# A change to a kernel

A Trainium2 kernel in raw Bass. Each change is traced through the code before it is run; then its result is given, and at the end why.

## The inputs

From the reference program:

~~~python
D_MODEL = 1024
BATCH = 1
SEQ = 256
DEPTH = 2
HEAD_DIM = 64
HGRN_WIDTH = D_MODEL // 4
HGRN_HEADS = HGRN_WIDTH // HEAD_DIM
HGRN_KEY_DIM = HEAD_DIM
HGRN_VAL_DIM = HEAD_DIM
HGRN_KEY_WIDTH = HGRN_HEADS * HGRN_KEY_DIM
HGRN_CHUNK = 64
ATTN_WIDTH = 3 * D_MODEL // 8
ATTN_HEADS = ATTN_WIDTH // HEAD_DIM
DILATED_PAIRS = ((128, 1), (512, 4), (2048, 16))
ATTN_BLOCK = 128
NUM_BUCKETS = 32
MAX_DISTANCE = 2048
SSM_WIDTH = D_MODEL - HGRN_WIDTH - ATTN_WIDTH
SSM_HEADS = SSM_WIDTH // HEAD_DIM
SSM_GROUPS = 2
SSM_STATE = 128
SSM_CONV = 4
SSM_CHUNK = 64
SSM_CONV_CH = SSM_WIDTH + 2 * SSM_GROUPS * SSM_STATE
MIX_WIDTH = HGRN_WIDTH + ATTN_WIDTH + SSM_WIDTH
IN_SIZES = (HGRN_KEY_WIDTH, HGRN_KEY_WIDTH, HGRN_WIDTH, HGRN_WIDTH, ATTN_WIDTH, ATTN_WIDTH, ATTN_WIDTH, SSM_WIDTH, SSM_CONV_CH, SSM_HEADS)
IN_COLS = 2 * HGRN_KEY_WIDTH + 2 * HGRN_WIDTH + 3 * ATTN_WIDTH + SSM_WIDTH + SSM_CONV_CH + SSM_HEADS
PEER_HEADS = 8
PEER_NKEYS = 128
PEER_DKEY = 128
def setup_inputs(seed=0):
    out = dict(first_inputs(seed))
    for name, value in second_inputs(seed + 1).items():
        if name != "x":
            out[name + "_2"] = value
    return out
def setup_inputs(seed=0):
    import zlib
    import numpy as np
    out = dict(_drawn_inputs(seed))
    spreads = {}
    factors = {'hgrn_norm_w': 6.446,
     'q_norm_w': 8.0,
     'k_norm_w': 8.0,
     'rel_bias': 3.554,
     'ssm_d': 5.503,
     'ssm_norm_w': 3.073,
     'ffn_norm_w': 8.0,
     'peer_w_query': 2.682,
     'peer_sub_keys': 2.692,
     'peer_down': 2.978,
     'peer_up': 2.681,
     'norm_mix_2': 4.598,
     'norm_ffn_2': 2.954,
     'norm_final_2': 8.21,
     'rg_conv_b_2': 3.059,
     'rg_b_a_2': 29.031,
     'rg_b_x_2': 22.028,
     'nsa_b_gate_2': 64.0,
     'nsa_pe_k_2': 64.0,
     'nsa_pe_v_2': 64.0}
    for name, (base, spread) in spreads.items():
        noise = np.random.default_rng([zlib.crc32(name.encode()), seed]).standard_normal(out[name].shape)
        drawn = base * np.exp(spread * noise) if base else spread * noise
        out[name] = jnp.asarray(drawn.astype(out[name].dtype))
    for name, factor in factors.items():
        out[name] = (out[name] * factor).astype(out[name].dtype)
    return out
~~~

## The kernel

This version passes the check below. Parts that the changes do not touch are left out, as marked.

~~~python
from contextlib import ExitStack
import numpy as np
import concourse.bass as bass
from concourse import mybir
F32 = mybir.dt.float32
U32 = mybir.dt.uint32
U8 = mybir.dt.uint8
ALU = mybir.AluOpType
ACT = mybir.ActivationFunctionType
AX = mybir.AxisListType
P = 128
T = 256
TT = T // P
D = 1024
KD = D // P
DEPTH = 2
HD = 64
SLOT = KD * 512
SLOTS = 3
EPS = 1e-6
U_I, U_G, U_Q, U_K, U_V, U_Z = 0, 256, 512, 896, 1280, 1664
IN_ORDER = (0, 5, 6, 1, 2, 3, 4)
AH = 6
SH = 6
SG = 2
PH = 8
TOPK = 16
NKEYS = 128
HYBRID_BLOCKS = 11
NSA_BLOCKS = 9
RG_BLOCKS_N = 7
STEPS_MLP = 32
RING = 4
NEG = -1.0e30
NUM_BUCKETS = 32
MAX_DISTANCE = 2048
NH = 16
NG = 4
NC = 15
ROWS = 64 * 3 + 384 + 6
COLS = 8 + 8 + 28 + 7 + 1
DT_TOK = 152
GT0, GT1, GT2 = 192, 160, 152
HALF = NKEYS // 2
GROUP = 4
GROUPS = DT_TOK // GROUP
TILES0, TILES1, TILES2 = 64, 32, 8
TILES = TILES0 + TILES1 + TILES2
GBUF = 4
CUT = tuple(HALF + 3 + 31 * n // 20 for n in range(GROUPS))
LATE_TILES = range(HALF, NKEYS, 2)
ROUTE_ORDER = (1, 0)
ROUTE_TILES = (1, 1, 1, 1, 2, 2)
EARLY_PAIR_AT = (28, 31, 35, 39, 41, 43, 46, 49, 59, 62)
EXP_AT = (15, 54)
WIDE, NARROW = 4, 4
CANDS = WIDE * TOPK + (TOPK - WIDE) * NARROW
CHOICE_AT = 62
# ... lines 59 to 64 stand in the diff
    return SLOT_ORDER[section][b % SLOTS]
def loads_until(section, b):
# ... lines 67 to 72 stand in the diff
    return (i + 2 * layer) % RING
def gated_before(s):
    return GROUP * sum(c < s for c in CUT)
def parts(s):
    g = gated_before(s)
    return (g > 0) + (g < DT_TOK)
def kept(s):
    return 2 + sum(parts(i) for i in range(s + 1)) + sum(c < s - 1 for c in CUT)
def put_by(s):
    return kept(s) + (s - 1 in CUT)
class Chain:
    def __init__(self, eng, sem):
        self.eng, self.sem, self.n = eng, sem, 0
    def add(self, ins):
        self.n += 1
        ins.then_inc(self.sem, 1)
    def sync(self):
        self.eng.wait_ge(self.sem, self.n)
    def link(self, ins):
        self.add(ins)
        self.sync()
def program(nc, I, out):
    ctx = ExitStack()
    with ctx:
        def sb(n, s, d=F32):
            return ctx.enter_context(nc.sbuf_tensor(n, s, d))
        ring = sb("weight_ring", [P, SLOTS * SLOT])
        X = sb("residual", [P, TT, D])
        HT = sb("hidden_T", [P, KD, T])
        arena = sb("arena", [P, 32768])
        ident = sb("identity", [P, P])
        hmask = sb("level_masks", [P, 8, P], U8)
        causal = sb("causal_T", [P, P])
        anti = sb("anti_identity", [P, P])
        iota = sb("iota_row", [P, P])
        pcols = sb("column_params", [P, DEPTH, COLS])
        prows = sb("row_params", [P, DEPTH, ROWS])
        pdts = sb("dt_params", [SH, DEPTH, 4])
        rcol = sb("rg_params", [P, 80])
        lball = sb("lower_bounds", [P, DEPTH, 2])
        lbs = sb("lower_bound_now", [P, DEPTH, 2, 2])
        subks = sb("sub_keys_T", [P, DEPTH, NKEYS])
        stat = sb("statistics", [P, 256])
        zrow = sb("zeros", [P, T])
        fold = sb("fold_parts", [P, 64 + 32 + 32])
        pick8 = sb("pick_eight", [P, P])
        pack = sb("choice_pack", [P, 2, P])
        picked = sb("choice_by_pair", [P, 2, TILES])
        adot = sb("pair_dots", [P, 8])
        cpair = sb("pair_weights", [P, 8])
        bank = [ctx.enter_context(nc.psum_tensor(f"bank{i}", [P, 512], F32)) for i in range(8)]
        class Places:
            def __init__(self, at=0):
                self.at = at
            def __call__(self, *dims):
                n = int(np.prod(dims))
                v = arena[:, self.at:self.at + n]
                self.at += n
                assert self.at <= 32768, self.at
                if len(dims) == 1:
                    return v
                names = "abcde"[:len(dims)]
                return v.rearrange(f"p ({' '.join(names)}) -> p {' '.join(names)}",
                                   **{c: s for c, s in zip(names[1:], dims[1:])})
        at = Places()
        QC = at(512)
        U = at(TT, 2048)
        XC = at(7, T)
        DT = at(T)
        MIX = at(TT, D)
        TOEP = at(AH, T)
        QK, SQ = at(TT, 12, HD), at(TT, 12, HD)
        QKT = at(6, T)
        PR = at(AH, 384)
        PT = at(AH, 3, P)
        SHARED_AT = at.at
        GE, LC, reset, BC = at(512), at(512), at(512), at(512)
        EX_AT = at.at
        EX = at(8, 512)
        KEY_AT = at.at
        KEY = at(512)
        QL, KL = at(2, 512), at(2, 512)
        AD_AT = at.at
        AD = at(TT, 4, P)
        AX01 = at(4, P)
        OH, OS, GS = at(TT, 4, HD), at(TT, 4, HD), at(TT, 4, HD)
        sel = at(SH, P)
        at2 = Places(SHARED_AT)
        ones, dtv, cum, tmp1, tmp2, tmp3, tmp4 = (at2(T) for _ in range(7))
        assert at2.at <= EX_AT
        at2 = Places(EX_AT)
        XV, XA = at2(7, T), at2(7, T)
        assert at2.at <= KEY_AT
        at2 = Places(EX_AT)
        YS, YQ = at2(TT, 384), at2(TT, 384)
        assert at2.at <= EX_AT + 7 * T
# ... lines 169 to 171 left out
        assert at2.at <= AD_AT
# ... lines 173 to 177 left out
        XN = at4(TT, D)
        JUNK = at4(TT, D)
        HACT = arena[:, 0:NKEYS * DT_TOK].rearrange("p (n t) -> p n t", t=DT_TOK)
# ... lines 181 to 187 left out
        early_scores = at4(16, NKEYS)
        assert at4.at <= NKEYS * DT_TOK
        at4 = Places(NKEYS * DT_TOK)
        PAIR = at4(GBUF, 2 * D)
        ACC, GX = at4(3, D), at4(2, D)
        at4 = Places(NKEYS * DT_TOK)
        S1 = (early_scores, at4(16, NKEYS))
        EQ = (CAND[:, 1, :, :].rearrange("p h (i j) -> p h i j", j=16), S1[1].rearrange("p (h i) n -> p h (i n)", h=PH)
              .rearrange("p h (i j) -> p h i j", j=16))
        at4 = Places(NKEYS * DT_TOK + 2 * 2 * D)
        QT = at4(PH, T)
        at5 = Places(2 * TT * D)
        YG, RG_Y, XR, RG_R, RG_I, RG_T, RG_V, RG_A = (at5(KD, T) for _ in range(8))
        rt = at5(8, 8)
        at6 = Places(2 * TT * D)
# ... lines 203 to 211 left out
        OA = at6(TT, D)
# ... lines 213 to 215 left out
        assert at5.at <= 24576 and at6.at <= 24576
# ... lines 217 to 222 left out
        nrow = at6(48 + D)
        scratch = ring[:, 2 * SLOT:3 * SLOT]
# ... lines 225 to 245 left out
        stream_names = "step_loaded0 step_loaded1 step_loaded2 step_loaded3 step_used hidden_ready stream_added dve_chain".split()
        peer_names = (
            "gate_bent gate_exp_ready choice_ready choice_turned choice_T "
            "onehots_equal onehots_ready gates_product hidden_kept gated late_gated routing_done pack_ready "
# ... lines 250 to 252 left out
        late_names = (
            "rg_gates rg_gate_act rg_half rg_tanh rg_root_in rg_root rg_state "
            "cmp_hidden cmp_bias cmp_biased cmp_act cmp_out cmp_copied nsa_scores nsa_biased nsa_negmax nsa_probs "
            "nsa_turned nsa_PT nsa_product nsa_copied nsa_gates nsa_loaded final_out"
        ).split()
        names = front_names + stream_names + peer_names + mlp_names + late_names
        S = {n: ctx.enter_context(nc.semaphore(n)) for n in names}
        block_loaded = [ctx.enter_context(nc.semaphore(f"block_loaded{i}")) for i in range(SLOTS)]
        cols_loaded = ctx.enter_context(nc.semaphore("cols_loaded"))
        params_loaded = ctx.enter_context(nc.semaphore("params_loaded"))
        zeros_ready = ctx.enter_context(nc.semaphore("zeros_ready"))
        first_loaded = ctx.enter_context(nc.semaphore("first_loaded"))
        const_loaded = ctx.enter_context(nc.semaphore("const_loaded"))
        bias_product = ctx.enter_context(nc.semaphore("bias_product"))
        masks_ready = ctx.enter_context(nc.semaphore("masks_ready"))
        bounds_exp = ctx.enter_context(nc.semaphore("bounds_exp"))
        bounds_done = ctx.enter_context(nc.semaphore("bounds_done"))
        bias_ready = ctx.enter_context(nc.semaphore("bias_ready"))
        bias_stored = ctx.enter_context(nc.semaphore("bias_stored"))
        section_done = ctx.enter_context(nc.semaphore("section_done"))
        section_open = ctx.enter_context(nc.semaphore("section_open"))
        section_passed = ctx.enter_context(nc.semaphore("section_passed"))
        pack_moved = ctx.enter_context(nc.semaphore("pack_moved"))
        pair_loaded = [ctx.enter_context(nc.semaphore(f"pair_loaded{i}")) for i in range(GBUF)]
        out_stored = ctx.enter_context(nc.semaphore("out_stored"))
        toep_dram = nc.dram_tensor("distance_bias_scratch", (AH, 384), F32, kind="Internal").ap()
        block = ctx.enter_context(nc.Block())
        def section_end(eng, n):
            eng.drain().then_inc(section_done, 1)
            eng.wait_ge(section_open, n + 1)
            eng.sem_inc(section_passed, 1)
        @block.sync
        def _(sp):
            def block(n, b, load):
                s = slot_of(n, b)
                sp.dma_start(ring[:, s * SLOT:(s + 1) * SLOT], load(b)).then_inc(block_loaded[s], 16)
            def dense(n, load, loaded=SLOTS):
                for b in range(loaded, SECTION_BLOCKS[n]):
                    if b >= SLOTS:
                        sp.wait_ge(S["proj_done"], 2 * (b - SLOTS + 1) + 2 * (b == HYBRID_BLOCKS - 1))
                    block(n, b, load)
            def clear(group):
                for name in group:
                    sp.sem_clear(S[name])
            def mixer_loads():
                sp.dma_start(TOEP, bass.AP(tensor=toep_dram.tensor, offset=0, ap=[[1, P], [384, AH], [1, T]])).then_inc(
                    S["toeplitz_loaded"], 16)
                sp.dma_start(sel[0:SH, :, :], I["c_sel"]).then_inc(S["sel_loaded"], 16)
            def stream(n, steps, load, ahead=None):
                sp.wait_ge(S["proj_done"], 2 * SECTION_BLOCKS[n])
                for r in range(RING):
                    sp.dma_start(ring[:, r * 2048:(r + 1) * 2048], load(r)).then_inc(S[f"step_loaded{r}"], 16)
                if ahead:
                    sp.wait_ge(S["hidden_ready"], 1)
                    sp.wait_ge(S["hidden_act"], 1)
                    sp.wait_ge(S["hidden_gated"], 1)
                    clear(front_names)
                with sp.Fori(1, steps // RING) as it:
                    for r in range(RING):
                        sp.wait_ge(S["step_used"], it * RING + (r - RING + 1))
                        sp.dma_start(ring[:, r * 2048:(r + 1) * 2048], load(it * RING + r)).then_inc(
                            S[f"step_loaded{r}"], 16)
                if ahead:
# ... lines 316 to 343 stand in the diff
                sp.sem_inc(section_passed, 1)
                clear(group)
                sp.drain().then_inc(section_open, 1)
            hybrid_block = [lambda b: I["dense_h"][0, b], lambda b: I["dense_h"][1, b]]
            sp.dma_start(X[:], I["x"].rearrange("b (t p) d -> p (b t) d", p=P)).then_inc(first_loaded, 16)
            sp.dma_start(ident[:], I["c_ident"]).then_inc(first_loaded, 16)
            block(0, 0, hybrid_block[0])
            for dst, name in ((lball, "lower_bounds_in"), (arena[:, 30300:31324].rearrange("p (l t) -> p l t", t=P), "c_masks"),
                              (causal, "c_causal"), (anti, "c_anti"), (iota, "c_iota")):
                sp.dma_start(dst[:], I[name]).then_inc(const_loaded, 16)
            sp.dma_start(arena[0:NUM_BUCKETS + 1, 31600:31600 + AH], I["rel_bias_aug"]).then_inc(const_loaded, 16)
            sp.dma_start(arena[0:NUM_BUCKETS + 1, 31700:31700 + 384], I["c_bucket"]).then_inc(const_loaded, 16)
            block(0, 1, hybrid_block[0])
            block(0, 2, hybrid_block[0])
            sp.wait_ge(bias_ready, 1)
            sp.dma_start(toep_dram, arena[0:AH, 32200:32200 + 384]).then_inc(bias_stored, 16)
            sp.wait_ge(bias_stored, 16)
            rg_block = lambda b: I["dense_rg"][b]
# ... lines 362 to 372 stand in the diff
                src = I[name].partition_broadcast(P) if name == "rows_nsa" else I[name]
                sp.dma_start(dst, src).then_inc(S["nsa_loaded"], 16)
            dense(2, rg_block)
            stream(2, STEPS_MLP, lambda i: I["mlp"][0, i], nsa_block)
            section_clear(2, stream_names + mlp_names)
            dense(3, nsa_block)
            stream(3, STEPS_MLP, lambda i: I["mlp"][1, i])
            y = out["y"].rearrange("b (t p) d -> p (b t) d", p=P)
            for tt in range(TT):
                sp.wait_ge(S["final_out"], tt + 1)
                sp.dma_start(y[:, tt, :], XN[:, tt, :]).then_inc(out_stored, 16)
            sp.wait_ge(out_stored, 16 * TT)
        @block.tensor
        def _(pe):
            mm = nc.tensor.matmul
            section = [0]
            def turn(o, i, n=P):
                return nc.tensor.transpose(o, i, ident[0:n, 0:n])
            def norm(count):
                for _ in range(16):
                    mm(bank[1][:, 0:P], ident[:], ident[:], start=True, stop=True)
                for tt in range(TT):
                    pe.wait_ge(S["norm_scaled"], count * TT + tt + 1)
                    for kq in range(2):
                        for k in range(4):
                            last = turn(bank[tt * 2 + kq][:, k * P:(k + 1) * P],
                                        XN[:, tt, (kq * 4 + k) * P:(kq * 4 + k + 1) * P])
                        last.then_inc(S["norm_turned"], 1)
            def turn_rows(src, turned):
                for tt in range(TT):
                    for kq in range(2):
                        for k in range(4):
                            last = turn(bank[tt * 2 + kq][:, k * P:(k + 1) * P],
                                        src[:, tt, (kq * 4 + k) * P:(kq * 4 + k + 1) * P])
                        last.then_inc(turned, 1)
            def blk(b):
                s = slot_of(section[0], b)
                pe.wait_ge(block_loaded[s], 16 * loads_until(section[0], b))
                if b >= 2:
                    pe.wait_ge(S["proj_out_act"], b - 1)
                    pe.wait_ge(S["proj_out_dve"], b - 1)
                return ring[:, s * SLOT:(s + 1) * SLOT].rearrange("p (k n) -> p k n", k=KD)
            def rows(b, src, n=512, between={}):
                w = blk(b)
                for tt in range(TT):
                    for k in range(KD):
                        last = mm(bank[4 + 2 * (b % 2) + tt][:, 0:n], src[:, k, tt * P:(tt + 1) * P], w[:, k, 0:n],
                                  start=k == 0, stop=k == KD - 1)
                        if k < KD - 1 and (tt, k) in between:
                            between[tt, k]()
                    last.then_inc(S["proj_done"], 1)
            def out_rows(first):
                w = [blk(first), blk(first + 1)]
                for tt in range(TT):
                    for c in range(2):
                        for k in range(KD):
                            last = mm(bank[4 + 2 * ((first + c) % 2) + tt][:], HT[:, k, tt * P:(tt + 1) * P], w[c][:, k, :],
                                      start=k == 0, stop=k == KD - 1)
                        last.then_inc(S["proj_done"], 1)
            def out_halves(first, src, ready):
                w = [blk(first), blk(first + 1)]
                for k0 in (0, KD // 2):
# ... lines 435 to 453 left out
            def stream(steps):
                outs = [bank[4 + o] for o in range(4)]
                def up(i, r):
                    pe.wait_ge(S[f"step_loaded{r}"], i * (16 // RING) + 16 if isinstance(i, int) else i * 4 + 16)
                    for k in range(KD):
                        last = mm(bank[r % 2][:, 0:T], ring[:, r * 2048 + k * P:r * 2048 + (k + 1) * P], HT[:, k, :],
                                  start=k == 0, stop=k == KD - 1)
                    last.then_inc(S["hidden_ready"], 1)
                def down(i, r, first=False, final=False):
                    pe.wait_ge(S["hidden_gated"], i + (r + 1))
                    for o in range(4):
                        last = mm(outs[o][:], act_c[:, r, (o // 2) * P:(o // 2 + 1) * P],
                                  ring[:, r * 2048 + 1024 + (o % 2) * 512:r * 2048 + 1024 + (o % 2 + 1) * 512],
                                  start=first, stop=final)
                        if final or o == 3:
                            last.then_inc(S["step_used"], 1)
                up(0, 0)
                up(0, 1)
                for r in range(RING):
                    down(0, r, first=r == 0)
                    up(RING if r + 2 >= RING else 0, (r + 2) % RING)
                with pe.Fori(1, steps // RING - 1) as it:
                    for r in range(RING):
                        down(it * RING, r)
                        up(it * RING + (RING if r + 2 >= RING else 0), (r + 2) % RING)
                i = steps - RING
                for r in range(RING):
                    down(i, r, final=r == RING - 1)
                    if r + 2 < RING:
                        up(i, r + 2)
            pe.wait_ge(first_loaded, 32)
            def hybrid(l):
# ... lines 486 to 601 left out
                columns(2, tiles=3, small=SH, between={(1, 3): lambda: level(1), (2, 0): lambda: level(2), (2, 3): lambda: level(3),
                                                       (2, 6): lambda: level(4), (3, 2): lambda: level(5), (3, 5): lambda: level(6)})
                rows(3, HT, between={(0, 0): lambda: level(7), (0, 3): lambda: level(8)})
                rows(4, HT, between={(0, 1): hgrn_product, (0, 4): ssm_groups, (1, 6): ssm_small})
                rows(5, HT, between={(0, 4): ssm_rows})
                rows(6, HT, between={(0, 2): ssm_product, (1, 2): qk_turn})
                for h in range(4):
                    att_scores(h)
                att_turn(0)
                att_scores(4)
                att_turn(1)
                att_values(0)
                att_scores(5)
                for h in range(2, AH):
                    att_turn(h)
                    att_values(h - 1)
                att_values(AH - 1)
                pe.wait_ge(S["mix_part"], 4)
                turn_rows(MIX, S["mix_turned"])
                pe.wait_ge(S["mix_T"], 4)
                out_rows(7)
                norm(1)
                pe.wait_ge(S["norm_hidden"], 8)
                columns(9)
                columns(10)
                pe.wait_ge(S["proj_out_act"], 11)
                pe.wait_ge(S["proj_out_dve"], 11)
                pe.wait_ge(params_loaded, 80)
                for tt in ROUTE_ORDER:
                    for h in range(PH):
                        for c in range(2):
                            last = mm(bank[tt * 4 + h // 4 * 2 + c][:, (h % 4) * P:(h % 4 + 1) * P],
                                      QT[64 * c:64 * c + 64, h, tt * P:(tt + 1) * P], subk[64 * c:64 * c + 64, :],
                                      start=True, stop=True)
                            if h % 4 == 3:
                                last.then_inc(S["key_scores"], 1)
                pe.wait_ge(S["hidden_kept"], 2)
                for k in range(KD):
                    for rep in range(2):
                        mm(bank[4 + k // 4][64 * rep:64 * rep + 64, (k % 4) * P:(k % 4 + 1) * P], HT[:, k, GT0:T], ident[:],
                           start=True, stop=True)
                    for rep in range(4):
                        last = mm(bank[6 + k // 4][32 * rep:32 * rep + 32, (k % 4) * P:(k % 4 + 1) * P], HT[:, k, GT1:GT0], ident[:],
                                  start=True, stop=True)
                last.then_inc(S["pair_rows"], 1)
                peer(l)
            def peer(l):
                def hidden(s):
                    i, r = s // 2, buffer_of(l, s // 2)
                    pe.wait_ge(S[f"step_loaded{r}"], 16 * (i // RING + 1))
                    pe.wait_ge(S["hidden_kept"], kept(s - 3) if s >= 3 else 2)
                    w = ring[:, r * 2048 + (s % 2) * 1024:r * 2048 + (s % 2 + 1) * 1024]
                    for k in range(KD):
                        last = mm(bank[s % 3][:, 0:DT_TOK], w[:, k * P:(k + 1) * P], HT[:, k, 0:DT_TOK],
                                  start=k == 0, stop=k == KD - 1)
                    last.then_inc(S["hidden_ready"], 1)
                def gates(n):
                    pe.wait_ge(S["onehots_ready"], GROUP * (n + 1))
                    if n >= 5:
                        pe.wait_ge(S["gated"], n - 4)
                    for j in range(GROUP):
                        last = mm(bank[3 + n % 5][:, j * P:(j + 1) * P], OH1[:, n % 3, j, :], OH2[:, n % 3, j, :],
# ... lines 664 to 677 stand in the diff
                    hidden(s)
                pe.wait_ge(S["choice_ready"], 6)
                for w, src in enumerate((N1, N2, TS)):
                    turn(bank[3 + w][:, 0:P], src[:, 0, :, :].rearrange("p a b -> p (a b)"))
                    turn(bank[3 + w][:, P:DT_TOK], src[0:DT_TOK - P, 1, :, :].rearrange("p a b -> p (a b)"),
                         DT_TOK - P).then_inc(S["choice_turned"], 1)
                for s in range(CHOICE_AT, HALF):
                    hidden(s)
                for s in range(HALF, NKEYS):
                    hidden(s)
                    for n in range(GROUPS):
                        if CUT[n] == s:
                            gates(n)
                pe.wait_ge(S["gated"], GROUPS)
                pe.wait_ge(S["hidden_kept"], kept(CUT[-1] + 2))
                for s in range(NKEYS):
                    if s > CUT[0]:
                        pe.wait_ge(S["late_gated"], s - CUT[0])
                    back(s)
                    if s == LATE_ROWS_AT:
                        for k in range(KD):
                            last = mm(bank[2 + k // 4][0:TILES2, (k % 4) * P:(k % 4 + 1) * P], HT[:, k, GT2:GT1], ident[:],
                                      start=True, stop=True)
                        last.then_inc(S["pair_rows"], 1)
                    if s == LATE_ROWS_AT + 24:
                        pe.wait_ge(S["pair_rows"], 8)
# ... lines 704 to 710 stand in the diff
                    mm(bank[2 + q][GT0 - P:P, :], fold[:, 0:64], ACC[:, 0, q * 512:(q + 1) * 512], start=True, stop=True)
                    mm(bank[2 + q][GT1 - P:GT0 - P, :], fold[:, 64:96], ACC[:, 1, q * 512:(q + 1) * 512], start=True, stop=True)
                    mm(bank[2 + q][0:GT1 - P, :], fold[:, 96:128], ACC[:, 2, q * 512:(q + 1) * 512], start=True, stop=True)
                pe.wait_ge(S["down_copied"], 4)
                for k in range(KD):
                    last = turn(bank[k // 4][:, (k % 4) * P:(k % 4 + 1) * P], OT[:, k, 0:P])
                last.then_inc(S["back_turned"], 1)
                for k in range(KD):
                    last = turn(bank[2 + k // 4][0:DT_TOK - P, (k % 4) * P:(k % 4 + 1) * P], OT[:, k, P:DT_TOK])
                last.then_inc(S["back_turned"], 1)
            for l in range(DEPTH):
                section[0] = l
                hybrid(l)
                section_end(pe, l)
            section[0] = DEPTH
            norm(0)
            pe.wait_ge(S["norm_hidden"], 4)
            for b in range(3):
                columns(b)
            w = blk(3)
            for n in range(4):
                pe.wait_ge(S["conv_done"], n + 1)
                for j in range(2):
                    c = 2 * n + j
                    if c >= 4:
                        pe.wait_ge(S["rg_gate_act"], 2 * (c - 3))
                    for g in range(2):
                        for k in range(2):
                            last = mm(bank[c % 4][:, g * T:(g + 1) * T],
                                      w[:, 2 * n + k, g * 256 + j * P:g * 256 + (j + 1) * P], XR[:, 2 * n + k, :],
                                      start=k == 0, stop=k == 1)
                    last.then_inc(S["rg_gates"], 1)
            pe.wait_ge(S["rg_gates"], KD)
            pe.sem_inc(S["proj_done"], 2)
            columns(4)
            out_halves(5, RG_Y, S["rg_state"])
            norm(1)
            pe.wait_ge(S["norm_hidden"], 8)
            stream(STEPS_MLP)
            section_end(pe, DEPTH)
            section[0] = DEPTH + 1
            norm(0)
            pe.wait_ge(S["norm_hidden"], 4)
            for b in range(3):
                columns(b)
            for b in (3, 4):
                w = blk(b)
                for tt in range(TT):
                    for k in range(KD):
                        mm(bank[b - 3][:, tt * 256:(tt + 1) * 256], HT[:, k, tt * P:(tt + 1) * P], w[:, k, 256:512],
                           start=k == 0, stop=k == KD - 1)
                for g in range(NG):
                    for half in range(2):
                        for k in range(KD):
                            last = mm(bank[4 + 2 * (b % 2) + g // 2][64 * half:64 * half + 64, (g % 2) * T:(g % 2 + 1) * T],
                                      w[:, k, g * HD:(g + 1) * HD], HT[:, k, :], start=k == 0, stop=k == KD - 1)
                    if g % 2:
                        last.then_inc(S["proj_done"], 1)
            rows(5, HT, 48)
            blk(6)
            w1 = ring[:, 0:SLOT].rearrange("p (w r n) -> p w r n", w=2, r=32)
            pe.wait_ge(S["nsa_loaded"], 16 * 6)
# ... lines 773 to 848 left out
        def _(pool):
            for l in range(DEPTH):
# ... lines 851 to 855 left out
                for j in range(TILES):
# ... lines 857 to 868 left out
                    pool.indirect_dma_start(PAIR[:, j % GBUF, :], None, I["expert_rows"],
# ... lines 870 to 872 left out
            section_end(pool, DEPTH)
        @block.scalar
        def _(act):
# ... lines 876 to 889 left out
            act.dma_start(pcols[:], I["cols_h"].rearrange("l p c -> p l c")).then_inc(cols_loaded, 16)
            for l in range(DEPTH):
                act.dma_start(prows[:, l, :], I["rows_h"][l].partition_broadcast(P)).then_inc(params_loaded, 16)
            act.dma_start(pdts[:, :, 0:2], I["dts_h"].rearrange("l h c -> h l c")).then_inc(params_loaded, 16)
            act.dma_start(subks[:], I["subk_h"].rearrange("l p n -> p l n")).then_inc(params_loaded, 16)
            act.dma_start(rcol[:], I["cols_rg"]).then_inc(params_loaded, 16)
            act.wait_ge(first_loaded, 32)
            def hybrid(l):
# ... lines 898 to 974 left out
                def hidden(s):
                    g = gated_before(s)
                    act.wait_ge(S["hidden_ready"], s + 1)
                    if g:
                        if s - 3 > CUT[0]:
                            act.wait_ge(S["late_gated"], s - 3 - CUT[0])
# ... lines 981 to 983 left out
                def gates_ahead(n):
                    act.wait_ge(S["gated"], n + 1)
                    A(HACT[:, CUT[n] + 1:NKEYS, GROUP * n:GROUP * (n + 1)],
                      bank[3 + n % 5][:].rearrange("p (t n) -> p n t", t=GROUP)[:, CUT[n] + 1:NKEYS, :], ACT.Copy).then_inc(
# ... lines 988 to 1014 left out
                for s in range(HALF, NKEYS):
                    hidden(s)
                    for n in range(GROUPS):
                        if CUT[n] == s - 1:
# ... lines 1019 to 1021 left out
                    for n in range(3, GROUPS):
                        if CUT[n - 3] + 2 == s:
# ... lines 1024 to 1042 left out
            def stream_act(steps, func):
                with act.Fori(0, steps // RING) as it:
                    for r in range(RING):
                        act.wait_ge(S["hidden_ready"], it * RING + (r + 1))
                        A(act_g[:, r % 2, :], bank[r % 2][:, 0:T], func).then_inc(S["hidden_act"], 1)
            for l in range(DEPTH):
# ... lines 1049 to 1076 left out
            section_end(act, DEPTH)
# ... lines 1078 to 1118 left out
        def _(dve):
# ... lines 1120 to 1124 left out
            def norm_rows(count, tt, weights=None):
                dve.wait_ge(S["norm_squares"], TT * count + tt + 1)
                V.tensor_scalar(SST[:, 2 + tt:3 + tt], SST[:, tt:tt + 1], 1.0 / D, EPS, ALU.mult, ALU.add).then_inc(S["norm_mean"], 1)
# ... lines 1128 to 1174 left out
            def hybrid(l):
# ... lines 1176 to 1179 left out
                if l == 0:
# ... lines 1181 to 1187 left out
                    V.tensor_tensor(lball[:], lball[:], bc(lo.unsqueeze(1), [P, DEPTH, 2]), ALU.subtract).then_inc(bounds_done, 1)
# ... lines 1189 to 1420 left out
                def dot(j):
# ... lines 1422 to 1425 left out
                    rows = PAIR[:, j % GBUF, 0:D]
                    V.tensor_tensor_reduce(out=rows, in0=rows, in1=GX[:, group_of(j) % 2, :], scale=1.0, scalar=0.0, op0=ALU.mult, op1=ALU.add,
                                           accum_out=adot[:, j % 6:j % 6 + 1]).then_inc(S["pair_dot"], 1)
                def weigh(j):
                    dve.wait_ge(S["pair_weight"], j + 1)
                    rows, c = PAIR[:, j % GBUF, D:2 * D], cpair[:, j % 6:j % 6 + 1]
# ... lines 1432 to 1529 left out
                link(V.scalar_tensor_tensor(pack[:, 1, :], N1[:, 1, :, :].rearrange("p a b -> p (a b)"), float(NKEYS),
# ... lines 1531 to 1549 left out
                def keep(n):
                    c = CUT[n] + 1
                    dve.wait_ge(S["gates_product"], n + 1)
                    dve.wait_ge(S["hidden_kept"], kept(CUT[n]))
                    h = HACT[:, 0:c, GROUP * n:GROUP * (n + 1)]
                    V.tensor_tensor(h, h, bank[3 + n % 5][:].rearrange("p (t n) -> p n t", t=GROUP)[:, 0:c, :], ALU.mult).then_inc(
                        S["gated"], 1)
                def late(s):
                    g = gated_before(s)
                    dve.wait_ge(S["hidden_kept"], put_by(s))
                    V.tensor_tensor(HACT[:, s, 0:g], LATE[:, s % 3, 0:g], HACT[:, s, 0:g], ALU.mult).then_inc(S["late_gated"], 1)
# ... lines 1561 to 1565 left out
                for s in range(HALF, NKEYS):
                    if s > CUT[0]:
                        late(s)
                    for n in range(GROUPS):
                        if CUT[n] == s:
                            keep(n)
                            if n + 3 < GROUPS:
# ... lines 1573 to 1586 left out
            def stream_dve(steps, gated):
                with dve.Fori(0, steps // RING) as it:
                    for r in range(RING):
                        dve.wait_ge(S["hidden_act"], it * RING + (r + 1))
                        g = act_g[:, r % 2, :]
                        V.tensor_tensor(act_c[:, r, :], g, WT[:, bass.ds(it * RING + r, 1), :].rearrange("p a b -> p (a b)") if gated else g,
                                        ALU.mult).then_inc(S["hidden_gated"], 1)
                for o in range(4):
                    dve.wait_ge(S["step_used"], steps + o)
# ... lines 1596 to 1598 left out
            for l in range(DEPTH):
# ... lines 1600 to 1660 left out
            section_end(dve, DEPTH)
# ... lines 1662 to 1740 left out
            norm_added(7, ncol[:, 8:16])
            stream_dve(STEPS_MLP, False)
            for tt in range(TT):
                norm_rows(2, tt, nrow[:, 48:48 + D])
def t5_bucket(dist):
    exact = NUM_BUCKETS // 2
    d = np.maximum(dist, 1).astype(np.float32)
    large = exact + (np.log(d / exact) / np.log(MAX_DISTANCE / exact) * (NUM_BUCKETS - exact)).astype(np.int32)
    return np.where(dist < exact, dist, np.minimum(large, NUM_BUCKETS - 1)).astype(np.int32)
def constants():
    c = {}
    c["c_ident"] = np.eye(P, dtype=np.float32)
    c["c_anti"] = np.ascontiguousarray(np.eye(P, dtype=np.float32)[::-1])
    c["c_iota"] = np.tile(np.arange(P, dtype=np.float32), (P, 1))
    s, t = np.arange(P)[:, None], np.arange(P)[None, :]
    c["c_causal"] = (t >= s).astype(np.float32)
    masks = np.zeros((P, 8, P), np.float32)
    masks[:, 0] = s == t
    for lv in range(1, 8):
        b = 1 << (lv - 1)
        masks[:, lv] = (s // (2 * b) == t // (2 * b)) & ((s // b) % 2 == 0) & ((t // b) % 2 == 1)
    c["c_masks"] = masks
    sel = np.zeros((SH, SH, P), np.float32)
    for h in range(SH):
        sel[h, h] = 1.0
    c["c_sel"] = sel
    dist = T - 1 - np.arange(384)
    ok = np.maximum(dist, 0)
    times = sum(((ok % dil == 0) & (ok <= 128 * dil)).astype(int) for dil in (1, 4, 16))
    times = np.where(dist >= 0, times, 0)
    onehot = np.zeros((NUM_BUCKETS + 1, 384), np.float32)
    seen = times > 0
    onehot[t5_bucket(ok)[seen], np.arange(384)[seen]] = 1.0
    onehot[NUM_BUCKETS] = np.where(seen, np.log(np.maximum(times, 1)), NEG).astype(np.float32)
    c["c_bucket"] = onehot
    i = np.arange(P)[:, None]
    key, late, end = i - np.arange(P), P + i - np.arange(T), np.arange(NC) * 16 + 31
    d = np.concatenate([key, late, i - end, key, late, P + i - end], 1)
    c["c_distance"] = np.where(d >= 0, d, -NEG).astype(np.float32)
    c["c_valid"] = np.stack([np.arange(P) >= 31, np.ones(P, bool)], 1).astype(np.float32)
    return c
def blocks_of(w, n=512):
    rows, cols = w.shape
    pad = -cols % n
    if pad:
        w = np.concatenate([w, np.zeros((rows, pad), w.dtype)], 1)
    v = w.reshape(KD, P, (cols + pad) // n, n).transpose(2, 1, 0, 3)
    return v.reshape(-1, P, KD * n)
def by_column(v):
    return v.reshape(-1, P).T
def layouts(a):
    m = dict(constants())
    m["x"] = a["x"]
    m["rel_bias_aug"] = np.concatenate([a["rel_bias"], np.ones((1, AH), np.float32)])
    m["lower_bounds_in"] = a["hgrn_lower_bounds"].reshape(DEPTH, 2, P).transpose(2, 0, 1)
    m["dense_h"] = np.stack([np.concatenate([blocks_of(a["w_in"][l])[list(IN_ORDER)], blocks_of(a["w_out"][l]), blocks_of(a["peer_w_query"][l])])
                             for l in range(DEPTH)])
    m["cols_h"] = np.stack([np.concatenate([
        by_column(a["attn_norm_w"][l]), by_column(a["ffn_norm_w"][l]),
        a["ssm_conv_w"][l].reshape(4, 7, P).transpose(2, 1, 0).reshape(P, 28), by_column(a["ssm_conv_b"][l]),
        np.full((P, 1), l * NKEYS * NKEYS, np.float32)], 1) for l in range(DEPTH)])
    m["rows_h"] = np.concatenate([a["hgrn_norm_w"], a["q_norm_w"], a["k_norm_w"], a["ssm_norm_w"], a["ssm_d"]], 1)
    m["dts_h"] = np.stack([a["ssm_dt_bias"], a["ssm_a_log"]], 2)
# ... lines 1804 to 1811 stand in the diff
    m["dense_rg"] = np.concatenate([rg_in[2:4], rg_in[0:1], blocks_of(gates), rg_in[1:2], blocks_of(a["rg_w_out_2"][0])])
    m["cols_rg"] = np.concatenate([
        by_column(a["norm_mix_2"][0]), by_column(a["norm_ffn_2"][0]),
        a["rg_conv_w_2"][0].reshape(4, KD, P).transpose(2, 1, 0).reshape(P, 32), by_column(a["rg_conv_b_2"][0]),
        by_column(a["rg_b_a_2"][0]), by_column(a["rg_b_x_2"][0]), by_column(a["rg_lambda_2"][0])], 1)
    w1 = np.stack([a["nsa_w1_k_2"][0], a["nsa_w1_v_2"][0]]).reshape(2, 32, HD, HD).transpose(2, 0, 1, 3).reshape(HD, -1)
    m["dense_nsa"] = np.concatenate([blocks_of(a["nsa_w_in_2"][0]), np.concatenate([w1, w1])[None], blocks_of(a["nsa_w_out_2"][0])])
    m["cols_nsa"] = np.concatenate([by_column(a["norm_mix_2"][1]), by_column(a["norm_ffn_2"][1])], 1)
    m["rows_nsa"] = np.concatenate([a["nsa_b_gate_2"][0], a["norm_final_2"]])
    pe = np.stack([a["nsa_pe_k_2"][0], a["nsa_pe_v_2"][0]]).transpose(2, 0, 1)
    m["pe_nsa"] = np.concatenate([pe, pe])
    m["w2_nsa"] = np.stack([a["nsa_w2_k_2"][0], a["nsa_w2_v_2"][0]], 1)
    f = a["mlp_w_up_2"].shape[2] // P
    up = a["mlp_w_up_2"].reshape(2, KD, P, f, P).transpose(0, 3, 2, 1, 4).reshape(2, f, P, D)
    m["mlp"] = np.concatenate([up, a["mlp_w_down_2"].reshape(2, f, P, D)], 3)
    return {k: np.ascontiguousarray(v) for k, v in m.items()}
def kernel(**inputs):
    from concourse import bacc
    from concourse.bass_utils import run_bass_kernel_spmd
    arrays = layouts({k: np.asarray(v) for k, v in inputs.items()})
    nc = bacc.Bacc("TRN2", target_bir_lowering=False, num_devices=1)
    ins = {n: nc.dram_tensor("in_" + n, a.shape, mybir.dt.from_np(a.dtype), kind="ExternalInput").ap() for n, a in arrays.items()}
    y = nc.dram_tensor("y_out", (1, T, D), F32, kind="ExternalOutput").ap()
    program(nc, ins, {"y": y})
    r = run_bass_kernel_spmd(nc, [{"in_" + n: a for n, a in arrays.items()}], core_ids=[0])
    return r.results[0]["y_out"]
~~~

## The check

Each version is built for the chip and then run in the instruction-level simulator with its race detector on. The run must end, and the outputs must be finite and agree with the reference within bounds. A version can fail by a data race, a semaphore race, a deadlock, NaN or inf, wrong values, a read of memory that it has not written, or a refusal by the build. The simulator fills memory that was never written with NaN and refuses most reads of bytes that still belong to an earlier tile. The race detector takes semaphore waits and drains, with what follows from them, as order. Queue order serves between TensorE's matmuls and transposes, except in the row-tile case below; on another engine it does not order a compute instruction's write after an earlier compute instruction's read, whatever the distance. It also counts as data races, when nothing orders them, two engines on one PSUM bank and 32-partition quadrant, reads included; two matmuls from different row tiles of one tiling mode into one bank and quadrant; and two Pool instructions in which different Q7 cores both read or both write the same 16 partitions, the cores being counted from each operand's start partition. A wait on an engine's compute instruction covers its earlier compute instructions. Most reads of SBUF or PSUM bytes last written under another tensor's name are refused, padding included.

## Change 1, to the kernel above

~~~diff
--- before.py
+++ after.py
@@ -59,6 +59,7 @@
 LATE_ROWS_AT = 48
 LATE_ROWS_PAIR = 70
 PAIRS = NKEYS
+BACKS = NKEYS // 4
 SECTION_BLOCKS = (HYBRID_BLOCKS, HYBRID_BLOCKS, RG_BLOCKS_N, NSA_BLOCKS)
 SLOT_ORDER = ((0, 1, 2), (2, 0, 1), (2, 1, 0), (0, 1, 2))
 def slot_of(section, b):
@@ -67,6 +68,9 @@
     s = slot_of(section, b)
     earlier = sum(slot_of(n, i) == s for n in range(section) for i in range(SECTION_BLOCKS[n]))
     return earlier + b // SLOTS + 1
+def back_slot(layer, d):
+    return ((layer % 2, 1 - layer % 2, 2))[d % SLOTS]
+back_loaded = ("step_loaded0", "step_loaded2", "step_loaded1")
 def group_of(j):
     return 0 if j < TILES0 else 1 if j < TILES0 + TILES1 else 2
 def buffer_of(layer, i):
@@ -316,28 +320,33 @@
                     for b in range(SLOTS):
                         sp.wait_ge(S["step_used"], steps - 2 if b == 0 else steps + 3)
                         block(n + 1, b, ahead)
-            def peer(l, load, ahead):
+            def peer(l, load, load_back, ahead):
                 last_in_slot = {slot_of(l, b): b for b in range(HYBRID_BLOCKS)}
-                for i in range(PAIRS):
+                for i in range(PAIRS // 2):
                     r = buffer_of(l, i)
                     if i < RING:
                         sp.wait_ge(S["proj_done"], 2 * last_in_slot[r // 2] + 2)
-                    elif i < PAIRS // 2 + RING:
+                    else:
                         sp.wait_ge(S["hidden_ready"], 2 * (i - RING + 1))
+                    sp.dma_start(ring[:, r * 2048:(r + 1) * 2048], load(i)).then_inc(S[f"step_loaded{r}"], 16)
+                for d in range(BACKS):
+                    s = back_slot(l, d)
+                    if d < 2:
+                        sp.wait_ge(S["hidden_ready"], NKEYS - 4 + 4 * d)
+                    elif d == 2:
+                        sp.wait_ge(S["gated"], GROUPS)
+                        sp.wait_ge(S["late_gated"], NKEYS - 1 - CUT[0])
                     else:
-                        sp.wait_ge(S["step_used"], i - RING + 1 - PAIRS // 2)
-                    sp.dma_start(ring[:, r * 2048:(r + 1) * 2048], load(i)).then_inc(S[f"step_loaded{r}"], 16)
-                    if i == PAIRS // 2 + 16:
+                        sp.wait_ge(S["step_used"], d - 2)
+                    sp.dma_start(ring[:, s * SLOT:(s + 1) * SLOT], load_back(d)).then_inc(S[back_loaded[back_slot(l, d)]], 16)
+                    if d == 8:
                         sp.wait_ge(S["hidden_kept"], kept(NKEYS - 1))
-                        sp.wait_ge(S["gated"], GROUPS)
                         clear(front_names[:len(front_names) // 2])
-                    if i == PAIRS // 2 + 20:
+                    if d == 10:
                         clear(front_names[len(front_names) // 2:])
-                sp.wait_ge(S["late_gated"], NKEYS - 1 - CUT[0])
                 sp.wait_ge(S["pair_added"], TILES - GBUF)
                 for b in range(SLOTS):
-                    if b:
-                        sp.wait_ge(S["step_used"], PAIRS // 2 - 4 + 2 * b)
+                    sp.wait_ge(S["step_used"], BACKS - 2 + b)
                     block(l + 1, b, ahead)
             def section_clear(n, group):
                 sp.wait_ge(section_done, n * 4 + 4)
@@ -362,11 +371,11 @@
             nsa_block = lambda b: I["dense_nsa"][b]
             mixer_loads()
             dense(0, hybrid_block[0])
-            peer(0, lambda i: I["experts"][0, i], hybrid_block[1])
+            peer(0, lambda i: I["experts_down"][0, i], lambda d: I["experts_up"][0, d], hybrid_block[1])
             section_clear(0, stream_names + peer_names)
             mixer_loads()
             dense(1, hybrid_block[1])
-            peer(1, lambda i: I["experts"][1, i], rg_block)
+            peer(1, lambda i: I["experts_down"][1, i], lambda d: I["experts_up"][1, d], rg_block)
             section_clear(1, stream_names)
             for dst, name in ((ncol, "cols_nsa"), (nrow, "rows_nsa"), (ZC[:, :, 2, 0:32], "pe_nsa"), (W2[0:64], "w2_nsa"), (dcon, "c_distance"),
                               (valid, "c_valid")):
@@ -664,14 +673,14 @@
                                   start=True, stop=True)
                     last.then_inc(S["gates_product"], 1)
                 def back(s):
-                    i = NKEYS // 2 + s // 2
-                    r = buffer_of(l, i)
-                    pe.wait_ge(S[f"step_loaded{r}"], 16 * (i // RING + 1))
-                    w = ring[:, r * 2048 + (s % 2) * 1024:r * 2048 + (s % 2 + 1) * 1024]
+                    d = s // 4
+                    pe.wait_ge(S[back_loaded[back_slot(l, d)]], 16 * (PAIRS // 2 // RING + d // SLOTS + 1))
+                    at = back_slot(l, d) * SLOT + (s % 4) * 1024
+                    w = ring[:, at:at + 1024]
                     for k in range(KD):
                         last = mm(bank[4 + k // 2][:, (k % 2) * DT_TOK:(k % 2 + 1) * DT_TOK], w[:, k * P:(k + 1) * P], HACT[:, s, :],
                                   start=s == 0 and k % 2 == 0, stop=s == NKEYS - 1, skip_group_check=True)
-                    if s % 2:
+                    if s % 4 == 3:
                         last.then_inc(S["step_used"], 1)
                     return last
                 for s in range(CHOICE_AT):
@@ -704,7 +713,7 @@
                         for q in range(2):
                             last = mm(bank[2 + q][:], pick8[0:TILES2, :], GX[0:TILES2, 0, q * 512:(q + 1) * 512], start=True, stop=True)
                         last.then_inc(S["pair_rows"], 1)
-                pe.wait_ge(S["step_used"], PAIRS // 2)
+                pe.wait_ge(S["step_used"], BACKS)
                 pe.sem_inc(S["down_done"], 1)
                 pe.wait_ge(S["pair_added"], TILES)
                 for q in range(2):
@@ -1804,8 +1813,9 @@
     m["subk_h"] = a["peer_sub_keys"].transpose(0, 1, 3, 2).reshape(DEPTH, P, NKEYS)
     down = a["peer_down"].reshape(DEPTH, NKEYS, NKEYS, KD, P).transpose(0, 2, 4, 3, 1).reshape(DEPTH, NKEYS, P, D)
     up = a["peer_up"].reshape(DEPTH, NKEYS, NKEYS, D).transpose(0, 2, 1, 3)
-    pairs = lambda v: v.reshape(DEPTH, NKEYS // 2, 2, P, D).transpose(0, 1, 3, 2, 4).reshape(DEPTH, NKEYS // 2, P, 2 * D)
-    m["experts"] = np.concatenate([pairs(down), pairs(up)], 1)
+    by_steps = lambda v, n: v.reshape(DEPTH, NKEYS // n, n, P, D).transpose(0, 1, 3, 2, 4).reshape(DEPTH, NKEYS // n, P, n * D)
+    m["experts_down"] = by_steps(down, 2)
+    m["experts_up"] = by_steps(up, 4)
     m["expert_rows"] = np.concatenate([a["peer_down"].reshape(-1, D), a["peer_up"].reshape(-1, D)], 1)
     gates = np.concatenate([a["rg_w_a_2"][0], a["rg_w_x_2"][0]], 2).reshape(D, 512)
     rg_in = blocks_of(a["rg_w_in_2"][0])
~~~

### Trace

1. The diff, hunk by hunk.
- `BACKS = NKEYS // 4` = 32.
- `back_slot(layer, d)` maps d%3 to a ring slot: (0,1,2) for layer 0, (1,0,2) for layer 1. `back_loaded` maps slots 0, 1, 2 to `step_loaded0`, `step_loaded2`, `step_loaded1`.
- SP `peer`: 64 down loads of 2048 columns as before, then 32 up loads of 4096 columns through all three slots. New waits are on `hidden_ready`, `gated`, `late_gated` and `step_used`; the clears and next-section loads move.
- Call sites pass `experts_down` and `experts_up`.
- PE `back(s)`: new wait value, ring offset and increment period.
- PE: the final `step_used` wait becomes 32.
- Host: `by_steps` packs down by 2 and up by 4.

2. Does the host layout match the reads? `by_steps(up, 4)` reshapes to (2, 32, 4, 128, 1024), transposes to (2, 32, 128, 4, 1024) and flattens to (2, 32, 128, 4096). `I["experts_up"][l, d]` is [128, 4096], the shape of `ring[:, s * SLOT:(s + 1) * SLOT]`. Step s = 4d + (s % 4) lies at column `(s % 4) * 1024`, which `back` uses. With n = 2 the lambda equals the old `pairs`, so down data is unchanged. The local `at` in `back` hides the outer `Places` only inside that function, which makes no `Places` call.

3. Are slots 0 and 1 free at d = 0 and 1? Layer 0: buffer r = i % 4, slot 0 holds buffers 0 and 1, last used by i = 60 and 61, so hidden steps 120 to 123. SP waits `hidden_ready` 124 for d = 0, slot 0. Slot 1 ends with i = 62, 63, steps to 127; d = 1 waits 128. Layer 1: r = (i + 2) % 4, so i = 60, 61 lie in buffers 2, 3, slot 1, and `back_slot(1, 0)` is 1. d = 1 takes slot 0 after 128. The increments sit on the last matmul of each step, so the reads are complete.

4. Can a shared semaphore be met by the wrong DMA? The Trainium skill's DMA page warns that two in-flight DMAs on one semaphore can fill each other's count. Each `step_loadedR` receives 16 down loads, ending at 256. Layer 0, d = 0 adds to `step_loaded0` only after `hidden_ready` 124, hence after hidden(120) waited for 256. d = 1 adds to `step_loaded2` after 128, past i = 62. d = 2 adds to `step_loaded1` later still, past i = 61. Layer 1: d = 0 uses `step_loaded2`, whose last down load is i = 60, covered by 124; d = 1 uses `step_loaded0`, i = 62, covered by 128; d = 2 uses `step_loaded1`, i = 63.
PE waits `16 * (16 + d // SLOTS + 1)`: 272 for d = 0 to 2, 288 for d = 3 to 5, and 16 * 27 = 432 for d = 30, 31. Slot visits give exactly those totals. Two up loads on one semaphore are never in flight together: d = 3 waits `step_used` 1, which follows PE's wait for d = 0. No mixed count remains.

5. Reuse within the back loop. d waits `step_used >= d - 2`, meaning group d - 3, the former holder of the slot, is finished. d = 3: 1; d = 16: 14; d = 31: 29. `if s % 4 == 3` increments once per group, 32 in all, so `pe.wait_ge(S["step_used"], BACKS)` is met exactly at s = 127.

6. Slot 2 is also `scratch`. Is it written too early now? Formerly nothing landed there until `late_gated` and `pair_added >= TILES - GBUF` had passed; now d = 2 waits only for `gated` 38 and `late_gated` 127 - 67 = 60. The views cut from it stand in left-out lines 225 to 245. The candidates are the one-hots, `LATE` and the choice tables. One-hots: PE reads them in `gates(n)`, `keep(n)` waits `gates_product`, and `gated` 38 follows. `LATE`: the reader `late(127)` is the 60th `late_gated`, and it waits `put_by(127)`, so ACT's writes precede it too.
The choice tables feed the one-hots, earlier on DVE and ACT.

7. Does pair work, still running after d = 2, need slot 2? `PAIR`, `ACC` and `GX` take 8192 + 3072 + 2048 from 19456, ending at 32768 in the arena. `adot`, `cpair`, `pack`, `picked`, `pick8` and `fold` are separate tensors. The visible pair instructions name these, with `HT` and `ident`, also separate tensors. `OT` cannot be placed from the printed lines, but the old code loaded the next section into slot 2 without waiting for `down_copied`, so a slot 2 home would already have lost its data. A hidden temporary in slot 2 used by the pair tail is the one thing not excluded; no printed line shows one.

8. Can SP's stop at d = 2 deadlock? PE consumes groups 0 and 1 (s up to 7), then needs d = 2. That needs DVE to finish `late(127)` and ACT to finish hidden(127). ACT waits `hidden_ready`, already 128 before `back`, and `late_gated`; neither needs a back step. The pair rows that PE makes at s = 48 are for tiles from 96. The ten `EARLY_PAIR_AT` and 32 `LATE_TILES` entries suggest about 42 tiles before the late loop ends, short of 96. The interleaving lines are left out, but the printed counts show no loop. Gathers are issued on Pool and do not queue behind SP.

9. The clears. The first used to follow `step_used` 13 (back step 25), `hidden_kept` and `gated`; at d = 8 it follows `step_used` 6 (back step 23), `hidden_kept`, `gated` and now `late_gated`. The second moves from 17 (step 33) to 8 (step 31). PE has only `back` steps, waiting on stream and peer semaphores, between those points, so no `front_names` wait on PE is newly exposed. The DVE and ACT side has a stronger order than before. `section_clear` still resets `stream_names` after both layers.

10. Next-section loads. Waits are 30, 31, 32 for b = 0, 1, 2. Section 1 uses slots 2, 0, 1: last groups d = 29, 30, 31. Section 2 uses 2, 1, 0: in layer 1, d = 29 is slot 2, d = 30 slot 1, d = 31 slot 0. Each wait names exactly the last reader. `block_loaded` counts are untouched.

11. Operands: a 128-partition DMA of 16 KiB rows from SP is the shape of a dense block and far from the descriptor limit. Matmul operands keep their partitions and sizes, and PSUM use is unchanged. No tensor grows.

12. Weighing: counts, slots, layout and semaphore reuse close with real numbers. The riskiest new access is the d = 2 load into slot 2, closed for the late values and one-hots by `sp.wait_ge(S["gated"], GROUPS)` and `sp.wait_ge(S["late_gated"], NKEYS - 1 - CUT[0])`. What is left is an unseen user of slot 2, or an unseen wait on the old `step_used` count. The forecast is a pass.

Verdict before the run: it passes the check (chance of passing: 83 in 100).

### Result

The version passed the check. It also gave the right result on a Trainium2 chip.

## Why change 1 passed

A near version failed with a semaphore race:

~~~text
SemaphoreRace: SP (I-525) increments semaphore 160:step_loaded0 from 256 to 272 and is not ordered after PE (I-6523)'s wait for it >= 256, which can be met by SP (I-521) (incremented it to 256) and also by this update: on hardware the wait may pass after either.
~~~

From that version to this one:

~~~diff
--- before.py
+++ after.py
@@ -71,4 +71,5 @@
 def back_slot(layer, d):
     return ((layer % 2, 1 - layer % 2, 2))[d % SLOTS]
+back_loaded = ("step_loaded0", "step_loaded2", "step_loaded1")
 def group_of(j):
     return 0 if j < TILES0 else 1 if j < TILES0 + TILES1 else 2
@@ -338,5 +339,5 @@
                     else:
                         sp.wait_ge(S["step_used"], d - 2)
-                    sp.dma_start(ring[:, s * SLOT:(s + 1) * SLOT], load_back(d)).then_inc(S[f"step_loaded{d % SLOTS}"], 16)
+                    sp.dma_start(ring[:, s * SLOT:(s + 1) * SLOT], load_back(d)).then_inc(S[back_loaded[back_slot(l, d)]], 16)
                     if d == 8:
                         sp.wait_ge(S["hidden_kept"], kept(NKEYS - 1))
@@ -674,5 +675,5 @@
                 def back(s):
                     d = s // 4
-                    pe.wait_ge(S[f"step_loaded{d % SLOTS}"], 16 * (PAIRS // 2 // RING + d // SLOTS + 1))
+                    pe.wait_ge(S[back_loaded[back_slot(l, d)]], 16 * (PAIRS // 2 // RING + d // SLOTS + 1))
                     at = back_slot(l, d) * SLOT + (s % 4) * 1024
                     w = ring[:, at:at + 1024]
~~~

The place that could most easily have broken is the handover from down loads to up loads on shared semaphores in layer 1. There `buffer_of` gives (i + 2) % 4, so `step_loaded0`'s last down load is i = 62, waited for at 256 by hidden steps 124 and 125. The first up load waits only `hidden_ready` 124, which covers steps 0 to 123.

In this version `back_loaded[back_slot(l, d)]` ties the semaphore to the slot. Layer 1's d = 0 fills slot 1 and uses `step_loaded2`, whose last down load, i = 60, was waited for by steps 120 and 121. `step_loaded0` is touched at d = 1, after `hidden_ready` 128; `step_loaded1` (i = 63) later still.

The near version's `step_loaded{d % SLOTS}` gave d = 0 to `step_loaded0`. The message fits: I-525 takes it from 256 to 272 and is not ordered after PE's wait for 256, which I-521 should meet. I-521 is likely i = 62 and I-525 d = 0 of layer 1; in layer 0 the last is i = 60, covered by 124. The message states the rule. The DMA page gives its ground: two DMAs in flight on one semaphore can fill each other's count.

The trace in hindsight. The forecast was right. Step 4 decided it: it paired each first up load with the last down load on the same semaphore in both layers, which is exactly where the near version failed. Step 3 gave the matching slot order.

The recounted values hold: 272, 288 and 432; `late_gated` 60; `gated` 38; step 23 against 25 and 31 against 33 for the clears; 30, 31 and 32 for the next section.

Steps 6 and 7 rested on left-out lines 225 to 245 for the users of slot 2, and step 8 on left-out interleaving. The simulator and chip results show no harm from these in the runs made.

To carry over. When a new series of DMAs takes over semaphores from an earlier series, check for every layer's buffer rotation that the first new increment is ordered after the consumer's wait for the last old count on that same semaphore, or after the increments which that wait counts; freeing the destination slot is a separate condition.
